# A change to a kernel

A Trainium2 kernel in Tile for eight cores. Each change is traced through the code before it is run; then its result is given, and at the end why.

## The inputs

From the reference program:

~~~python
D_MODEL = 1024
BATCH = 1
SEQ = 256
DEPTH = 2
GRID_W = 64
CTX_LEN = 256
N_MIXERS = 2
N_ATTN_LAYERS = (DEPTH + 1) // 2
N_LRU_LAYERS = DEPTH // 2
HEAD_DIM = 64
N_HEADS = 16
N_KV_HEADS = 4
GROUP = N_HEADS // N_KV_HEADS
WINDOW = 128
ATTN_BLOCK = 128
ROPE_THETA = 10000.0
D_RNN = 1280
LRU_BLOCKS = 16
LRU_BLOCK_W = D_RNN // LRU_BLOCKS
CONV_W = 4
CONV_LEFT = 2
LRU_C = 8.0
N_EXPERTS = 64
TOP_K = 8
N_GROUPS = 8
TOPK_GROUPS = 4
D_EXPERT = 256
ROUTED_SCALE = 2.5
MOE_BLOCK = 128
RMS_EPS = 1e-6
kernel_name = 'hybrid_swa_sink_rglru_moe_dit'
~~~

## The kernel

This version passes the check below. Parts that the changes do not touch are left out, as marked.

~~~python
import ml_dtypes
import numpy as np
import concourse.bass as bass
from concourse import mybir
BF = mybir.dt.bfloat16
F32 = mybir.dt.float32
I32 = mybir.dt.int32
AF = mybir.ActivationFunctionType
OP = mybir.AluOpType
AX = mybir.AxisListType
ALL = [list(range(8))]
CORES = ("core_a", "core_b", "hbm")
EPS = 1e-6
NEWTON = 0.703952253
SYNC = mybir.DependencyInfo(mybir.DependencyClass.Sync, mybir.DependencyReason.DATA)
# ... lines 16 to 18 left out
def input_shard_spec():
    return {
        "ada_w": (None, None, CORES),
# ... lines 22 to 25 left out
        "lru_conv_w": (None, None, CORES),
        "lru_conv_b": (None, CORES),
        "lru_wa": (None, None, CORES, None, None),
        "lru_wx": (None, None, CORES, None, None),
        "lru_ba": (None, None, CORES),
        "lru_bx": (None, None, CORES),
        "lru_lam": (None, None, CORES),
        "lru_w_out": (None, CORES, None),
    }
def _tables():
# ... lines 36 to 45 left out
    for T in (64, 32):
        n = (i // 16)[:, None] * T + np.arange(T // 16)[None, :] * 16 + (i % 16)[:, None]
        v = np.stack([0 * n, n // 64, n % 64, 0 * n + 1], axis=-1)
        tok.append(np.repeat(v[:, :, None, :], 8, axis=2).reshape(128, -1))
# ... lines 50 to 55 left out
def kernel(tc, ins, outs):
    nc = tc.nc
    pid = nc.partition_id()
# ... lines 59 to 62 left out
    with (
        tc.sbuf_pool(name="sb", bufs=1) as sb,
        tc.sbuf_pool(name="wt", bufs=1) as wt,
        tc.sbuf_pool(name="work", bufs=1) as wk,
        tc.psum_pool(name="psum", bufs=1) as pp,
    ):
        def ps(shape, dt=F32, tag="m", bufs=3):
            return pp.tile(shape, dt, tag=tag, bufs=bufs, name="ps_" + tag)
        cmb = sb.tile([128, 2, 8], BF, name="cmb")
        nc.sync.dma_start(out=cmb[:, 0], in_=ins["c"][0, :].rearrange("(p c) -> p c", c=8))
# ... lines 73 to 86 stand in the diff
        nc.sync.dma_start(out=X[:, 2:4], in_=ins["ctx"][0].rearrange("(i p) d -> p i d", p=128))
        load_ada(0)
        adab = sb.tile([1, 2, 768], BF, name="adab", tag="yb9")
        nc.scalar.dma_start(out=adab[:], in_=ins["ada_b"][:, :].rearrange("(o l) n -> o l n", o=1))
        rowsA = sb.tile([64, 128], BF, name="rowsA")
        nc.vector.memset(rowsA[:], 0.0)
        nc.scalar.dma_start(out=rowsA[0:16, :], in_=ins["norm1_g"][:, :].rearrange("l (c p) -> (l c) p", p=128))
        nc.scalar.dma_start(out=rowsA[16:32, :], in_=ins["norm2_g"][:, :].rearrange("l (c p) -> (l c) p", p=128))
        nc.scalar.dma_start(out=rowsA[32:40, :], in_=ins["final_g"][:].rearrange("(c p) -> c p", p=128))
        wqkv = ins["attn_w_qkv"][0].rearrange("(c p) n -> p c n", p=128)
        wq = sb.tile([128, 2, 8, 128], BF, name="wq", tag="xg", bufs=2)
        wk2 = sb.tile([128, 2, 8, 128], BF, name="wk2", tag="xg", bufs=2)
        wv = sb.tile([128, 8, 64], BF, name="wv", tag="PTb")
        kvh = pid // 2
        nc.sync.dma_start(out=wq[:, 0], in_=wqkv[:, :, bass.ds(pid * 128, 128)])
        nc.sync.dma_start(out=wk2[:, 0, :, 0:64], in_=wqkv[:, :, bass.ds(kvh * 64 + 1024, 64)])
        nc.sync.dma_start(out=wv[:], in_=wqkv[:, :, bass.ds(kvh * 64 + 1280, 64)])
        xo = sb.tile([64, 1024], BF, name="xo", tag="on")
        nc.sync.dma_start(out=xo[0:32, :], in_=ins["x"][0, bass.ds(pid * 32, 32), :])
# ... lines 106 to 118 stand in the diff
        nc.gpsimd.dma_start(out=sink[:], in_=ins["attn_sink"][0:1, bass.ds(pid * 2, 2)].to_broadcast([128, 2]))
        rbias = sb.tile([64, 2, 64], BF, name="rbias")
        nc.gpsimd.dma_start(out=rbias[:], in_=ins["moe_router_bias"][:, :].unsqueeze(0).to_broadcast([64, 2, 64]))
# ... lines 122 to 131 stand in the diff
        zrow = sb.tile([1, 512], BF, name="zrow")
        nc.vector.memset(zrow[:], 0.0)
        b4 = sb.tile([1, 4], BF, name="b4")
        nc.vector.memset(b4[:], 0.0)
        nc.vector.memset(b4[:, 0:2], 1.0)
        iota1 = sb.tile([128, 256], BF, name="iota1")
        nc.gpsimd.iota(iota1[:], [[1, 256]], base=1, channel_multiplier=0, allow_small_or_imprecise_dtypes=True)
        tok = [cm[:, 512:640].rearrange("p (t e k) -> p t e k", e=8, k=4), cm[:, 640:704].rearrange("p (t e k) -> p t e k", e=8, k=4)]
        iota8 = sb.tile([128, 8], F32, name="iota8")
# ... lines 141 to 144 left out
        nc.scalar.activation(th[:], cmb[:], AF.Tanh, scale=0.5)
        sc = sb.tile([128, 2, 8], F32, name="sc")
        nc.vector.scalar_tensor_tensor(out=sc[:], in0=th[:], scalar=1.0, in1=cmb[:], op0=OP.add, op1=OP.mult)
# ... lines 148 to 153 left out
        def ada_layer(l):
            pm = ps([128, 6, 4])
# ... lines 156 to 161 left out
            nc.vector.tensor_tensor(out=ml[:], in0=pm[:, :, 2:4], in1=ml[:], op=OP.add)
# ... lines 163 to 165 left out
            mods.append(mv)
            return trig
        def gather(dst, src):
            with tc.collective(replica_groups=ALL, shared_outs=[dst[:]], sems=1) as cc:
                (s,) = cc.sems
                inc = cc.remote_dma_broadcast_einops(dst[:], src, remote_sem=s, repeat="R p f -> S p R f")
                cc.wait_inc(s, inc, acquire=[dst[:]])
                return cc.last_trigger
        def alltoall(dst, src, pattern="R p S f -> S p R f"):
            with tc.collective(replica_groups=ALL, shared_outs=[dst[:]], sems=1) as cc:
                (s,) = cc.sems
                inc = cc.remote_dma_broadcast_einops(dst[:], src, remote_sem=s, rearrange=pattern)
                cc.wait_inc(s, inc, acquire=[dst[:]])
        def rsqrt(out, ms, shape, nm):
            y = wk.tile(shape, F32, name=nm + "y")
            t = wk.tile(shape, F32, name=nm + "t")
            nc.vector.tensor_scalar(out=t[:].bitcast(I32), in0=ms.bitcast(I32), scalar1=1, scalar2=None, op0=OP.logical_shift_right)
            nc.vector.tensor_scalar(out=y[:].bitcast(I32), in0=t[:].bitcast(I32), scalar1=-1.0, scalar2=float(0x5F1FFFF9), op0=OP.mult, op1=OP.add)
            for k, add, o in ((-1.0, 2.38924456, y[:]), (-0.5 * NEWTON * NEWTON, 1.5, out)):
                nc.vector.scalar_tensor_tensor(out=t[:], in0=y[:], scalar=k, in1=y[:], op0=OP.mult, op1=OP.mult)
                nc.vector.tensor_tensor(out=t[:], in0=t[:], in1=ms, op=OP.mult)
                nc.vector.scalar_tensor_tensor(out=o, in0=t[:], scalar=add, in1=y[:], op0=OP.add, op1=OP.mult)
        def amul(l, g0, s0, nm):
            A = sb.tile([128, 8, 2], F32, name=nm)
            nc.vector.scalar_tensor_tensor(out=A[:], in0=mods[l][:, 8 * s0:8 * s0 + 8, :], scalar=1.0,
                                           in1=colA[:, g0:g0 + 8].unsqueeze(2).to_broadcast([128, 8, 2]), op0=OP.add, op1=OP.mult)
            return A
        def bc(v, nv, n):
            return v.unsqueeze(3).to_broadcast([128, 8, nv, n])
        first = ada_layer(0)
        zt = sb.tile([128, 1024], BF, name="zt", tag="xb")
        nc.vector.memset(zt[:], 0.0)
        for l in range(2):
            for i in range(5 - 2 * l):
                d = nc.sync.dma_start(out=fd[l][128 * i:128 * i + 128, :], in_=zt[:])
# ... lines 201 to 212 stand in the diff
        for h in range(2):
            wo.append(wt.tile([128, 4, 1024], BF, tag="wgu", bufs=6, name=f"wo{h}"))
            load(wo[h], rows(ins["attn_w_o"][0])[:, 4 * h:4 * h + 4], 4, first)
# ... lines 216 to 225 stand in the diff
            t = wt.tile([128, 8, 512], BF, tag="wgu", bufs=6, name=f"wgu{l}_{e}")
            load(t[:, :, 0:256], rows(ins["moe_w_gate"][l, e]), n, after)
            load(t[:, :, 256:512], rows(ins["moe_w_up"][l, e]), n, after)
            wgu[l, e] = t
        def load_dn(l, e, after=None):
            t = wt.tile([128, 2, 1024], BF, tag="wdn", bufs=8, name=f"wdn{l}_{e}")
# ... lines 232 to 240 stand in the diff
        for e in range(3, 8):
            load_dn(0, e, first)
        load_gu(0, 3, 4)
# ... lines 244 to 250 stand in the diff
        load_dn(1, 1)
# ... lines 252 to 258 stand in the diff
            load_dn(1, 5 + e)
        load_gu(1, 3, 8)
        load_gu(1, 4, 8)
        ss = sb.tile([128, 4], F32, name="ss")
        xn = sb.tile([128, 4, 1024], BF, name="xn", tag="xn")
        xT = sb.tile([128, 8, 512], BF, name="xT", tag="fx")
        rs0 = sb.tile([128, 4], F32, name="rs0")
        for g in range(2):
            for i in (2 * g, 2 * g + 1):
                if i % 2:
                    nc.scalar.activation(xn[:, i], X[:, i], AF.Square, accum_out=ss[:, i:i + 1])
                else:
                    nc.vector.scalar_tensor_tensor(out=xn[:, i], in0=X[:, i], scalar=1.0, in1=X[:, i], op0=OP.mult, op1=OP.mult, accum_out=ss[:, i:i + 1])
            sg2 = ss[:, 2 * g:2 * g + 2]
            nc.vector.tensor_scalar(out=sg2, in0=sg2, scalar1=1024.0 * EPS, scalar2=None, op0=OP.add)
            rsqrt(rs0[:, 2 * g:2 * g + 2], sg2, [128, 2], f"r0{g}")
            for i in (2 * g, 2 * g + 1):
                nc.vector.tensor_scalar(out=xn[:, i], in0=X[:, i], scalar1=rs0[:, i:i + 1], scalar2=None, op0=OP.mult)
                pt = ps([128, 8, 128], BF, tag="t", bufs=2)
                for c in range(8):
                    nc.tensor.transpose(pt[:, c, :], xn[:, i, 128 * c:128 * c + 128], idb)
                (nc.scalar.copy if i % 2 else nc.vector.tensor_copy)(out=xT[:, :, 128 * i:128 * i + 128], in_=pt[:])
        pA = ps([128, 64], BF)
        nc.tensor.transpose(pA[:], rowsA[:], idb[0:64, 0:64])
# ... lines 283 to 287 left out
        pt = ps([128, 8, 64], BF, tag="t", bufs=2)
        for c in range(8):
            nc.tensor.transpose(pt[:, c, :], xo[:, 128 * c:128 * c + 128], idb[0:64, 0:64])
        nc.vector.tensor_copy(out=xr[:], in_=pt[:])
        nc.gpsimd.tensor_copy(out=wk2[:, 0, :, 64:128], in_=wk2[:, 0, :, 0:64])
        for w in (wk2, wq):
            wa = w[:, 0].rearrange("p c (b h k) -> p c b h k", h=2, k=16)
            wb_ = w[:, 1].rearrange("p c (b h k) -> p c b h k", h=2, k=16)
            if w is wq:
                nc.vector.tensor_scalar(out=wb_[:, :, :, 0, :], in0=wa[:, :, :, 1, :], scalar1=-1.0, scalar2=None, op0=OP.mult)
                nc.vector.tensor_copy(out=wb_[:, :, :, 1, :], in_=wa[:, :, :, 0, :])
            else:
                nc.scalar.activation(wb_[:, :, :, 0, :], wa[:, :, :, 1, :], AF.Copy, scale=-1.0)
                nc.scalar.copy(wb_[:, :, :, 1, :], wa[:, :, :, 0, :])
        A1 = amul(0, 0, 1, "A1_0")
        hT = sb.tile([128, 8, 512], BF, tag="hT", name="hT")
        for c in range(8):
            for v in range(2):
                dst, src = hT[:, c, 256 * v:256 * v + 256], xT[:, c, 256 * v:256 * v + 256]
                if c % 3 == 2:
                    nc.scalar.activation(dst, src, AF.Identity, scale=A1[:, c, v:v + 1], bias=mods[0][:, c, v:v + 1])
                else:
                    nc.vector.tensor_scalar(out=dst, in0=src, scalar1=A1[:, c, v:v + 1], scalar2=mods[0][:, c, v:v + 1], op0=OP.mult, op1=OP.add)
        qk = []
        for nm, w, tg in (("q", wq, "m"), ("k", wk2, "s")):
            pq = ps([128, 512], tag=tg, bufs=3 if tg == "m" else 2)
            pr = ps([128, 256], tag=tg, bufs=3 if tg == "m" else 2)
            for c in range(8):
                nc.tensor.matmul(pq[:], w[:, 0, c, :], hT[:, c, :], start=(c == 0), stop=(c == 7))
            for c in range(8):
                nc.tensor.matmul(pr[:], w[:, 1, c, :], hT[:, c, 0:256], start=(c == 0), stop=(c == 7))
            raw = sb.tile([128, 512], BF, name=nm + "raw", tag="Pb" if nm == "q" else "hn")
            t1 = wk.tile([128, 256], F32, name="rp1")
            t2 = wk.tile([128, 256], F32, name="rp2")
            nc.scalar.copy(raw[:, 256:512], pq[:, 256:512])
            nc.vector.tensor_tensor(out=t1[:], in0=pq[:, 0:256], in1=cs[:, 0, :], op=OP.mult)
            nc.vector.tensor_tensor(out=t2[:], in0=pr[:], in1=cs[:, 1, :], op=OP.mult)
            nc.vector.tensor_tensor(out=raw[:, 0:256], in0=t1[:], in1=t2[:], op=OP.add)
            qk.append(raw)
        qT, kT = qk
        vv = sb.tile([128, 4, 64], BF, name="vv")
        pv = ps([128, 4, 64], tag="t", bufs=2)
        for i in range(4):
            for c in range(8):
                nc.tensor.matmul(pv[:, i, :], hT[:, c, 128 * i:128 * i + 128], wv[:, c, :], start=(c == 0), stop=(c == 7))
        nc.scalar.copy(vv[:], pv[:])
        oT = sb.tile([128, 8, 64], BF, name="oT", tag="oT")
        Pall = sb.tile([128, 2, 1536], BF, name="Pall", tag="xn")
        for hh in range(2):
            hs = slice(64 * hh, 64 * hh + 64)
            st = wk.tile([128, 4, 4], F32, name="st", bufs=2)
            Pa = Pall[:, hh]
            Sc = ps([128, 2, 256]) if hh == 0 else pp.tile([128, 2, 256], F32, tag="f", bufs=1, name="Sc1")
            S4, P4 = [], []
            for u in range(4):
                if u < 2:
                    S = (ps([128, 512], tag="s", bufs=2) if hh == 0 else ps([128, 512]))[:]
                    P4.append(Pa[:, 512 * u:512 * u + 512])
                else:
                    S = Sc[:, u - 2]
                    P4.append(Pa[:, 512 + 256 * u:768 + 256 * u])
                k0, nk = (0, 512) if u < 2 else (256, 256)
                nc.tensor.matmul(S, qT[hs, 128 * u:128 * u + 128], kT[hs, k0:k0 + nk], start=True, stop=u >= 2)
                if u < 2:
                    mc = 128 if u == 0 else 0
                    nc.tensor.matmul(S[:, mc:mc + 128], idb, msk[:, 128 * u:128 * u + 128], start=False, stop=True)
                nc.vector.reduce_max(out=st[:, 0, u:u + 1], in_=S, axis=AX.X)
                S4.append(S)
            nc.vector.tensor_scalar(out=st[:, 0], in0=st[:, 0], scalar1=0.125, scalar2=sinkf[:, hh:hh + 1], op0=OP.mult, op1=OP.max)
            nc.vector.tensor_scalar(out=st[:, 1], in0=st[:, 0], scalar1=-1.0, scalar2=None, op0=OP.mult)
            for u in range(4):
                nc.scalar.activation(P4[u], S4[u], AF.Exp, scale=0.125, bias=st[:, 1, u:u + 1], accum_out=st[:, 2, u:u + 1])
            nc.scalar.activation(st[:, 3], st[:, 1], AF.Exp, bias=sinkf[:, hh:hh + 1])
            nc.vector.tensor_tensor(out=st[:, 2], in0=st[:, 2], in1=st[:, 3], op=OP.add)
            nc.vector.reciprocal(out=st[:, 2], in_=st[:, 2])
            for u in range(4):
# ... lines 364 to 367 left out
                pt = ps([128, 4, 128], BF, tag="t", bufs=2)
                for kc in range(n):
                    nc.tensor.transpose(pt[:, kc, :], P[:, 128 * kc:128 * kc + 128], idb)
                PT = wk.tile([128, 4, 128], BF, name="PT", bufs=3)
                (nc.vector.tensor_copy if u % 2 else nc.scalar.copy)(out=PT[:, 0:n], in_=pt[:, 0:n])
                po = ps([128, 128], tag="s", bufs=2)
                for kc in range(n):
                    nc.tensor.matmul(po[hs, :], vv[:, k0 // 128 + kc, :], PT[:, kc, :], start=(kc == 0), stop=(kc == n - 1))
                o0 = 0 if u < 2 else 32
                (nc.scalar.copy if u % 2 else nc.vector.tensor_copy)(out=oT[hs, 4 * (u % 2):4 * (u % 2) + 4, o0:o0 + 32], in_=po[hs, :].rearrange("p (a b) -> p a b", b=32))
        oR = sb.tile([128, 8, 64], BF, name="oR")
        alltoall(oR, oT[:])
        py = ps([128, 8, 64])
        for m in range(8):
            for r in range(8):
                nc.tensor.matmul(py[:, m, :], wo[r // 4][:, r % 4, 128 * m:128 * m + 128], oR[:, r, :], start=(r == 0), stop=(r == 7))
# ... lines 384 to 402 stand in the diff
            t = wk.tile([128, 8, T], F32, tag="rt", name="rt" + str(T))
            o = sb.tile([128, 8, T], F32, name=nm, tag="xa" if nm[:4] == "xmoe" else "x1")
            for h in range(2):
                c4 = slice(4 * h, 4 * h + 4)
                nc.vector.tensor_tensor(out=t[:, c4].rearrange("p c (v n) -> p c v n", v=nv), in0=y[:, c4].rearrange("p c (v n) -> p c v n", v=nv),
                                        in1=mods[l][:, 8 * gs + 4 * h:8 * gs + 4 * h + 4, 0:nv].unsqueeze(3).to_broadcast([128, 4, nv, n]), op=OP.mult)
                nc.vector.tensor_tensor(out=o[:, c4], in0=t[:, c4], in1=x_in[:, c4], op=OP.add)
            return o
        def norm(x, A, sh, nv, T, out):
            n = T // nv
            sq = wk.tile([128, 8, T], BF, tag="sq", name="sq" + str(T))
            pm = ps([128, T])
            for h in range(2):
                nc.scalar.activation(sq[:, 4 * h:4 * h + 4], x[:, 4 * h:4 * h + 4], AF.Square)
# ... lines 417 to 422 left out
            nc.vector.tensor_scalar(out=ms[:], in0=pm[:], scalar1=1024.0 * EPS, scalar2=None, op0=OP.add)
            rsqrt(r_[:], ms[:], [128, T], "rq" + str(T))
            rb = r_[:].unsqueeze(1).to_broadcast([128, 8, T])
            if sh is None:
# ... lines 427 to 429 left out
            nc.vector.tensor_tensor(out=out.rearrange("p c (v n) -> p c v n", v=nv), in0=xA[:].rearrange("p c (v n) -> p c v n", v=nv), in1=bc(sh, nv, n), op=OP.add)
        def one_block(l, xe, idx, wcol, wg, wd, C, nm):
            pt_ = ps([128, 8, C], BF, tag="t", bufs=2)
            for c in range(8):
                nc.tensor.transpose(pt_[:, c, :], xe[:, 128 * c:128 * c + 128], idb[0:C, 0:C])
            xt = wk.tile([128, 8, C], BF, name=f"xt{l}", tag="xt", bufs=2)
            nc.vector.tensor_copy(out=xt[:], in_=pt_[:])
            p_ = ps([128, 4, C], tag="s", bufs=2)
            for j in range(4):
                for c in range(8):
                    nc.tensor.matmul(p_[:, j, :], wg[:, c, 128 * j:128 * j + 128], xt[:, c, :], start=(c == 0), stop=(c == 7))
            sg_ = wk.tile([128, 2, C], BF, name="sge", bufs=2)
            nc.scalar.activation(sg_[:], p_[:, 0:2, :], AF.Silu)
            act = wk.tile([128, 2, C], BF, name="acte", bufs=3)
            nc.vector.tensor_tensor(out=act[:], in0=sg_[:], in1=p_[:, 2:4, :], op=OP.mult)
            y = wk.tile([C, 1024], BF, name=f"ye{l}", tag="ye", bufs=3)
            for h in range(2):
                q_ = ps([C, 512])
                for j in range(2):
                    nc.tensor.matmul(q_[:], act[:, j, :], wd[:, j, 512 * h:512 * h + 512], start=(j == 0), stop=(j == 1))
                if h == 0:
                    nc.scalar.activation(y[:, 0:512], q_[:], AF.Copy, scale=wcol)
                else:
                    nc.vector.tensor_scalar(out=y[:, 512:1024], in0=q_[:], scalar1=wcol, scalar2=None, op0=OP.mult)
            nc.gpsimd.indirect_dma_start(fd[l][:, :], bass.IndirectOffsetOnAxis(ap=idx, axis=0), y[:], None, compute_op=OP.add)
        def stage_load(l, e, stg):
            nc.gpsimd.dma_start(out=stg[0][:, :, 0:256], in_=ins["moe_w_gate"][l, bass.ds(e, 1)].rearrange("o (c p) n -> p (o c) n", p=128))
            nc.gpsimd.dma_start(out=stg[0][:, :, 256:512], in_=ins["moe_w_up"][l, bass.ds(e, 1)].rearrange("o (c p) n -> p (o c) n", p=128))
            nc.gpsimd.dma_start(out=stg[1][:], in_=ins["moe_w_down"][l, bass.ds(e, 1)].rearrange("o (c p) n -> p (o c) n", p=128))
        def slots(l, n, P, W4, C, nm):
            NT = 4 - 2 * l
            N = 128 * NT
            pm = ps([C, n, 4])
# ... lines 463 to 465 left out
            wsl = wk.tile([C, n], F32, name="wsl" + nm)
            ii = wk.tile([C, n], F32, name="ii" + nm)
            idx = wk.tile([C, n], I32, name="idx" + nm)
            m4 = wk.tile([C, n, 4], F32, name="m4" + nm)
            nc.vector.tensor_copy(out=m4[:], in_=pm[:])
            nc.vector.scalar_tensor_tensor(out=ii[:], in0=m4[:, :, 1], scalar=64.0, in1=m4[:, :, 2], op0=OP.mult, op1=OP.add)
            nc.vector.scalar_tensor_tensor(out=ii[:], in0=m4[:, :, 3], scalar=dsl[0:C, l, 0:1], in1=ii[:], op0=OP.mult, op1=OP.add)
            nc.vector.tensor_scalar(out=idx[:], in0=ii[:], scalar1=dsl[0:C, l, 1:2], scalar2=None, op0=OP.add)
            nc.vector.tensor_copy(out=wsl[:], in_=m4[:, :, 0])
            return idx, wsl
        def fetch(l, xe, idx):
            nc.gpsimd.indirect_dma_start(xe, None, hd[l][:, :], bass.IndirectOffsetOnAxis(ap=idx, axis=0))
        def moe(l, x_in, nv, T):
            N = 8 * T
            NT = N // 128
            C = CAP[l]
            stg = (sb.tile([128, 8, 512], BF, tag="fx", name=f"stgu{l}"), sb.tile([128, 2, 1024], BF, tag="xn", name=f"stgd{l}"))
# ... lines 483 to 485 left out
            hb16 = sb.tile([128, 8, T], BF, name=f"h2b{l}", tag="h2b0")
            nc.scalar.copy(hb16[:], h[:])
            pl = ps([T, 64])
# ... lines 489 to 491 left out
            nc.scalar.activation(sco[:], pl[:], AF.Tanh, scale=0.5)
            hn = sb.tile([T, 1024], BF, name=f"hn{l}", tag="hn")
            for i in range(2):
                pt_ = ps([T, 4, 128], BF, tag="t", bufs=2)
                for c in range(4):
                    nc.tensor.transpose(pt_[:, c, :], hb16[:, 4 * i + c, :], idb)
                nc.scalar.copy(hn[:, 512 * i:512 * i + 512], pt_[:].rearrange("t c p -> t (c p)"))
            nc.vector.tensor_scalar(out=sco[:], in0=sco[:], scalar1=0.5, scalar2=0.5, op0=OP.mult, op1=OP.add)
            se = wk.tile([T, 64], F32, name=f"se{l}")
            nc.vector.tensor_tensor(out=se[:], in0=sco[:], in1=rbias[0:T, l, :], op=OP.add)
# ... lines 502 to 505 left out
            nc.vector.tensor_tensor(out=gsc[:, 0, :], in0=g8[:, :, 0], in1=g8[:, :, 1], op=OP.add)
# ... lines 507 to 509 left out
            nc.vector.tensor_tensor(out=sev, in0=sev, in1=gsc[:, 2, :].unsqueeze(2).to_broadcast([T, 8, 8]), op=OP.add)
# ... lines 511 to 518 left out
            with tc.collective(replica_groups=ALL, shared_outs=[wr[:], hd[l][0:N, :]], sems=2) as cc:
                sw, sh = cc.sems
                iw = cc.remote_dma_broadcast_einops(wr[:], wn[:], remote_sem=sw, rearrange="R (t p) (S e) -> S (R p) t e", sizes={"p": 16, "e": 8})
                ih = cc.remote_dma_broadcast_einops(hd[l][0:N, :], hn[:], remote_sem=sh, repeat="R p f -> S (R p) f")
                cc.wait_inc(sw, iw, acquire=[wr[:]])
                cc.wait_inc(sh, ih, acquire=[hd[l][0:N, :]])
            pg = ps([128, 4, T])
# ... lines 526 to 539 left out
            pq = ps([128, NT + 1, 8])
# ... lines 541 to 551 left out
            P = sb.tile([128, NT, 8, C], BF, tag="X", name=f"P{l}")
            xes, blocks = [], []
            for g in range(2):
                xe = sb.tile([C, 4, 1024], BF, tag="xg", bufs=2, name=f"xe{l}{g}")
                for q in range(2):
# ... lines 557 to 561 left out
                    for e in range(2):
                        fetch(l, xe[:, 2 * q + e, :], idx[:, e:e + 1])
                        blocks.append((xe[:, 2 * q + e, :], idx[:, e:e + 1], wsl[:, e:e + 1], wgu[l, e0 + e], wdn[l, e0 + e]))
# ... lines 565 to 570 left out
            nc.vector.scalar_tensor_tensor(out=rem[:], in0=cnt[:], scalar=8.0, in1=iota8[:], op0=OP.mult, op1=OP.add)
            nc.vector.tensor_reduce(out=r1[:, 0:1], in_=rem[:], op=OP.max, axis=AX.X)
            nc.vector.tensor_scalar(out=hot[:], in0=rem[:], scalar1=r1[:, 0:1], scalar2=None, op0=OP.is_equal)
            nc.vector.scalar_tensor_tensor(out=rem[:], in0=hot[:], scalar=-float(C) if EXTRA[l] else 0.0, in1=cnt[:], op0=OP.mult, op1=OP.add)
            nc.vector.tensor_reduce(out=r1[:, 1:2], in_=rem[:], op=OP.max, axis=AX.X)
            nc.vector.tensor_scalar(out=ri[:, 0:1], in0=r1[:, 1:2], scalar1=float(C), scalar2=None, op0=OP.is_gt)
            hb_ = hot[:].unsqueeze(1).to_broadcast([128, NT, 8])
            def picked(pos1, w1, nm):
                Pb = sb.tile([128, NT, C], BF, tag="Pb", name="Pb" + nm)
                for t in range(NT):
                    nc.vector.tensor_scalar(out=Pb[:, t, :], in0=iota1[:, 0:C], scalar1=pos1[:, t:t + 1], scalar2=None, op0=OP.is_equal)
                Wb = wk.tile([128, NT, 4], BF, name="Wb" + nm)
                nc.vector.tensor_copy(out=Wb[:], in_=tok[l][:, :, 0, :])
                nc.vector.tensor_copy(out=Wb[:, :, 0], in_=w1[:])
                idx, wsl = slots(l, 1, lambda e, t: Pb[:, t, :], lambda e, t: Wb[:, t, :], C, nm)
                xb = sb.tile([C, 1024], BF, tag="xb", name="xb" + nm)
                fetch(l, xb[:], idx[:, 0:1])
                return xb[:], idx[:, 0:1], wsl[:, 0:1]
            if EXTRA[l]:
                nc.vector.tensor_tensor(out=rem[:], in0=hot[:], in1=iota8[:], op=OP.mult)
                nc.vector.tensor_reduce(out=r1[:, 2:3], in_=rem[:], op=OP.max, axis=AX.X)
# ... lines 592 to 597 left out
                nc.vector.tensor_reduce(out=pos9[:], in_=ph[:], op=OP.max, axis=AX.X)
                nc.vector.tensor_scalar(out=pos9[:], in0=pos9[:], scalar1=-float(C), scalar2=None, op0=OP.add)
# ... lines 600 to 602 left out
                nc.vector.tensor_reduce(out=w9[:], in_=wh[:], op=OP.max, axis=AX.X)
                blocks.append(picked(pos9, w9, f"9{l}") + stg)
            if l == 0:
                lru_cols.extend(lru_constants())
            for i, (xe, idx, wcol, wg, wd) in enumerate(blocks):
                if l == 0 and i == 8:
                    ada_layer(1)
                one_block(l, xe, idx, wcol, wg, wd, C, f"{l}_{i}")
            flag = nc.values_load(ri[0:1, 0:1], min_val=0, max_val=1)
            with tc.If(flag > 0):
# ... lines 613 to 615 left out
                if EXTRA[l]:
                    nc.vector.tensor_scalar(out=posf[:], in0=pos[:], scalar1=float(2 * C), scalar2=10000.0, op0=OP.is_le, op1=OP.mult)
                    nc.vector.tensor_tensor(out=posf[:], in0=posf[:], in1=hb_, op=OP.mult)
                    nc.vector.tensor_tensor(out=posf[:], in0=posf[:], in1=pos[:], op=OP.add)
                else:
                    nc.vector.tensor_copy(out=posf[:], in_=pos[:])
                for w in range(1, -(-N // C)):
                    with tc.For_i(0, 8, 1) as i:
                        stage_load(l, i, stg)
                        pw1 = wk.tile([128, NT], F32, name=f"pw1{l}")
                        nc.vector.tensor_scalar(out=pw1[:], in0=posf[:, :, bass.ds(i, 1)].rearrange("p t o -> p (t o)"), scalar1=-float(C * w), scalar2=None, op0=OP.add)
                        ww1 = wk.tile([128, NT], BF, name=f"ww1{l}")
                        nc.vector.tensor_copy(out=ww1[:], in_=wrf[:, :, bass.ds(i, 1)].rearrange("p t o -> p (t o)"))
                        one_block(l, *picked(pw1, ww1, f"f{l}"), *stg, C, f"f{l}")
            rcv = [sb.tile([128, T // 16, 512], BF, name=f"rcv{l}{half}", tag="xg", bufs=2) for half in range(2)]
            with tc.collective(replica_groups=ALL, shared_outs=[v[:] for v in rcv], sems=2) as cc:
                incs = [cc.remote_dma_broadcast_einops(rcv[half][:], fd[l][0:N, 512 * half:512 * half + 512], remote_sem=cc.sems[half],
                                                       rearrange="R (S t p) f -> S (R p) t f", sizes={"p": 16}) for half in range(2)]
# ... lines 634 to 637 left out
                    nc.tensor.matmul(pf[:, m, 16 * t:16 * t + 16], rcv[m // 4][:, t, 128 * (m % 4):128 * (m % 4) + 128], sel16, start=False, stop=(m == 7 and t == T // 16 - 1))
            return resid(x_in, pf[:], l, 5, nv, T, f"xmoe{l}")
        lru_cols = []
        x1 = resid(xr[:], py[:], 0, 2, 2, 64, "x1")
        x2 = moe(0, x1[:], 2, 64)
        for e in range(5, 8):
            load_gu(1, e, 4)
        colB, hk, nhk, hb = lru_cols
# ... lines 646 to 728 stand in the diff
        for r in range(8):
            nc.tensor.matmul(py2[:].rearrange("p m t -> p (m t)"), idb, yrcv[:, r, :], start=(r == 0), stop=(r == 7))
        x3 = resid(x2[:, :, 0:32], py2[:], 1, 2, 1, 32, "x3")
        x4 = moe(1, x3[:], 1, 32)
        fb = sb.tile([128, 8, 32], BF, name="fb")
        norm(x4[:], colA[:, 32:40].unsqueeze(2), None, 1, 32, fb[:])
        pt = ps([32, 8, 128], BF, tag="t", bufs=2)
        for c in range(8):
            nc.tensor.transpose(pt[:, c, :], fb[:, c, :], idb)
        on = sb.tile([32, 1024], BF, name="on")
        nc.vector.tensor_copy(out=on[:], in_=pt[:].rearrange("p c t -> p (c t)"))
        og = [sb.tile([32, 8, 512], BF, name=f"og{h}", tag="X" if h else "xn") for h in range(2)]
        with tc.collective(replica_groups=ALL, shared_outs=[v[:] for v in og], sems=2) as cc:
            incs = [cc.remote_dma_broadcast_einops(og[h][:], on[:, 512 * h:512 * h + 512], remote_sem=cc.sems[h], repeat="R p f -> S p R f") for h in range(2)]
# ... lines 743 to 746 left out
~~~

## The check

Each version is built for the chip and then run in the instruction-level simulator with its race detector on. The run must end, and the outputs must be finite and agree with the reference within bounds. A version can fail by a data race, a semaphore race, a deadlock, NaN or inf, wrong values, a read of memory that it has not written, or a refusal by the build. The simulator fills memory that was never written with NaN and refuses most reads of bytes that still belong to an earlier tile. Tile gives a tile its slot at its first write; tiles of one tag take their slots in the order in which the code first writes them, while other ready work may be reordered; a deadlock over slots is found when the kernel is built. The race detector takes semaphore waits and drains, with what follows from them, as order. Queue order serves between TensorE's matmuls and transposes, except in the row-tile case below; on another engine it does not order a compute instruction's write after an earlier compute instruction's read, whatever the distance. It also counts as data races, when nothing orders them, two engines on one PSUM bank and 32-partition quadrant, reads included; two matmuls from different row tiles of one tiling mode into one bank and quadrant; and two Pool instructions in which different Q7 cores both read or both write the same 16 partitions, the cores being counted from each operand's start partition. A wait on an engine's compute instruction covers its earlier compute instructions. Most reads of SBUF or PSUM bytes last written under another tensor's name are refused, padding included.

## Change 1, to the kernel above

~~~diff
--- before.py
+++ after.py
@@ -73,14 +73,22 @@
         nc.scalar.dma_start(out=cmb[:, 1], in_=ins["c_ctx"][:].rearrange("(p c) -> p c", c=8))
         cm = sb.tile([128, 720], BF, name="cm")
         nc.scalar.dma_start(out=cm[:], in_=cm_d[:, :])
+        def load(dst, src, n, after=None):
+            k = dst.shape[1] // n
+            for i in range(n):
+                d = nc.sync.dma_start(out=dst[:, k * i:k * i + k], in_=src[:, k * i:k * i + k])
+                if after is not None:
+                    tc.add_manual_dep(d.ins, after.ins.name, SYNC, reason="the exchange goes first")
         ada = [[], []]
-        def load_ada(l, after=None):
+        def load_ada(l):
             for h in range(2):
                 t = wt.tile([128, 4, 768], BF, tag="wgu", bufs=6, name=f"ada{l}{h}")
-                for i in range(2):
-                    d = nc.sync.dma_start(out=t[:, 2 * i:2 * i + 2], in_=ins["ada_w"][l].rearrange("(p c) n -> p c n", c=8)[:, 4 * h + 2 * i:4 * h + 2 * i + 2])
-                    if after is not None:
-                        tc.add_manual_dep(d.ins, after.ins.name, SYNC, reason="the exchange goes first")
+                src = ins["ada_w"][l].rearrange("(p c) n -> p c n", c=8)[:, 4 * h:4 * h + 4]
+                if l == 0:
+                    load(t, src, 2)
+                else:
+                    for i in range(3):
+                        load(t[:, :, 256 * i:256 * i + 256], src[:, :, 256 * i:256 * i + 256], 4)
                 ada[l].append(t)
         X = sb.tile([128, 4, 1024], BF, name="X", tag="X")
         nc.sync.dma_start(out=X[:, 0:2], in_=ins["x"][0].rearrange("(i p) d -> p i d", p=128))
@@ -106,13 +114,17 @@
         nc.sync.dma_start(out=xo[32:64, :], in_=ins["ctx"][0, bass.ds(pid * 32, 32), :])
         cs = sb.tile([128, 2, 256], F32, name="cs", tag="gel")
         nc.sync.dma_start(out=cs[:], in_=cs_d.rearrange("a p t -> p a t"))
-        rowsB = sb.tile([32, 80], BF, name="rowsB")
+        rowsB = sb.tile([24, 128], BF, name="rowsB")
         nc.vector.memset(rowsB[:], 0.0)
-        nc.gpsimd.dma_start(out=rowsB[18:22, :], in_=ins["lru_lam"][0].rearrange("d (n c) -> (d n) c", c=80))
-        nc.gpsimd.dma_start(out=rowsB[0:8, :], in_=ins["lru_conv_w"][0].rearrange("j (n c) -> (j n) c", c=80))
-        nc.gpsimd.dma_start(out=rowsB[8:10, :], in_=ins["lru_conv_b"][0].rearrange("(n c) -> n c", c=80))
-        nc.gpsimd.dma_start(out=rowsB[10:14, :], in_=ins["lru_ba"][0].rearrange("d (n c) -> (d n) c", c=80))
-        nc.gpsimd.dma_start(out=rowsB[14:18, :], in_=ins["lru_bx"][0].rearrange("d (n c) -> (d n) c", c=80))
+        for q in range(2):
+            nc.gpsimd.dma_start(out=rowsB[16:20, 32 * q:32 * q + 32], in_=ins["lru_conv_w"][0][:, 128:160])
+            nc.gpsimd.dma_start(out=rowsB[20:21, 32 * q:32 * q + 32], in_=ins["lru_conv_b"][0:1, 128:160])
+        nc.gpsimd.dma_start(out=rowsB[0:4, :], in_=ins["lru_conv_w"][0][:, 0:128])
+        nc.gpsimd.dma_start(out=rowsB[4:5, :], in_=ins["lru_conv_b"][0:1, 0:128])
+        for k, nm in ((5, "lru_ba"), (6, "lru_bx"), (7, "lru_lam")):
+            for d in range(2):
+                nc.gpsimd.dma_start(out=rowsB[8 * d + k:8 * d + k + 1, :], in_=ins[nm][0, d:d + 1, 0:128])
+            nc.gpsimd.dma_start(out=rowsB[16 + k:17 + k, 0:64].rearrange("o (d c) -> o d c", d=2), in_=ins[nm][0:1, :, 128:160])
         dsl = sb.tile([128, 2, 2], F32, name="dsl")
         nc.gpsimd.dma_start(out=dsl[:], in_=ds_d.rearrange("p (l k) -> p l k", l=2))
         sink = sb.tile([128, 2], BF, name="sink")
@@ -122,10 +134,13 @@
         rwb = sb.tile([128, 2, 8, 64], BF, name="rwb", tag="xb")
         for l in range(2):
             nc.gpsimd.dma_start(out=rwb[:, l], in_=ins["moe_router_w"][l].rearrange("(c p) n -> p c n", p=128))
-        wgate = sb.tile([80, 2, 2, 2, 80], BF, name="wgate")
-        for d in range(2):
-            nc.gpsimd.dma_start(out=wgate[:, 0, d], in_=ins["lru_wa"][0, d].rearrange("n c e -> c n e"))
-            nc.gpsimd.dma_start(out=wgate[:, 1, d], in_=ins["lru_wx"][0, d].rearrange("n c e -> c n e"))
+        wgate = sb.tile([128, 2, 2, 2, 160], BF, name="wgate")
+        nc.gpsimd.memset(wgate[:], 0.0)
+        for g, nm in enumerate(("lru_wa", "lru_wx")):
+            w = ins[nm][0].rearrange("d n c e -> n c d e")
+            nc.gpsimd.dma_start(out=wgate[0:80, 0, g, :, 0:80], in_=w[0])
+            nc.gpsimd.dma_start(out=wgate[80:128, 0, g, :, 80:160], in_=w[1, 0:48])
+            nc.gpsimd.dma_start(out=wgate[0:32, 1, g, :, 80:160], in_=w[1, 48:80])
         idb, msk, tri, sel16 = cm[:, 0:128], cm[:, 128:384], cm[:, 384:512], cm[:, 704:720]
         ones = sb.tile([128, 128], BF, name="ones")
         nc.vector.memset(ones[:], 1.0)
@@ -201,12 +216,6 @@
                 tc.add_manual_dep(d.ins, first.ins.name, SYNC, reason="the exchange goes first")
             d = nc.sync.dma_start(out=hd[l][512 - 256 * l:640 - 256 * l, :], in_=zt[:])
             tc.add_manual_dep(d.ins, first.ins.name, SYNC, reason="the exchange goes first")
-        def load(dst, src, n, after=None):
-            k = dst.shape[1] // n
-            for i in range(n):
-                d = nc.sync.dma_start(out=dst[:, k * i:k * i + k], in_=src[:, k * i:k * i + k])
-                if after is not None:
-                    tc.add_manual_dep(d.ins, after.ins.name, SYNC, reason="the exchange goes first")
         def rows(w):
             return w.rearrange("(c p) n -> p c n", p=128)
         wo = []
@@ -216,10 +225,10 @@
         sgu, sdn = [], []
         for l in range(2):
             sdn.append(wt.tile([128, 2, 1024], BF, tag="sdn", bufs=1, name=f"sdn{l}"))
-        def load_shared(l, after=None):
+        def load_shared(l, n, after=None):
             sgu.append(wt.tile([128, 8, 512], BF, tag="wgu", bufs=6, name=f"sgu{l}"))
-            load(sgu[l][:, :, 0:256], rows(ins["shared_w_gate"][l]), 2, after)
-            load(sgu[l][:, :, 256:512], rows(ins["shared_w_up"][l]), 2, after)
+            load(sgu[l][:, :, 0:256], rows(ins["shared_w_gate"][l]), n, after)
+            load(sgu[l][:, :, 256:512], rows(ins["shared_w_up"][l]), n, after)
             load(sdn[l], rows(ins["shared_w_down"][l]), 2, after)
         wgu, wdn = {}, {}
         def load_gu(l, e, n, after=None):
@@ -232,9 +241,9 @@
             for h in range(2):
                 load(t[:, :, 512 * h:512 * h + 512], rows(ins["moe_w_down"][l, e])[:, :, 512 * h:512 * h + 512], 2, after)
             wdn[l, e] = t
-        load_shared(0, first)
+        load_shared(0, 2, first)
         win = wt.tile([128, 8, 2, 160], BF, name="win")
-        wout = wt.tile([80, 2, 1024], BF, name="wout")
+        wout = wt.tile([128, 2, 1024], BF, name="wout")
         for e in range(3):
             load_gu(0, e, 4, first)
             load_dn(0, e, first)
@@ -244,7 +253,9 @@
         load_gu(0, 4, 4)
         for g in range(2):
             load(win[:, :, g], rows(ins["lru_w_in"][0])[:, :, bass.ds(pid * 160 + 1280 * g, 160)], 2, first)
-        load(wout, ins["lru_w_out"][0].rearrange("(n c) d -> c n d", c=80), 1, first)
+        nc.sync.dma_start(out=wout[:, 0, :], in_=ins["lru_w_out"][0][0:128, :])
+        for q in range(2):
+            nc.sync.dma_start(out=wout[32 * q:32 * q + 32, 1, :], in_=ins["lru_w_out"][0][128:160, :])
         for e in range(5, 8):
             load_gu(0, e, 8)
         load_dn(1, 0)
@@ -252,7 +263,7 @@
         load_ada(1)
         load_dn(1, 2)
         load_dn(1, 3)
-        load_shared(1)
+        load_shared(1, 8)
         load_dn(1, 4)
         for e in range(3):
             load_gu(1, e, 8)
@@ -384,19 +395,19 @@
         rw = sb.tile([128, 2, 8, 64], F32, name="rw")
         nc.gpsimd.tensor_copy(out=rw[:], in_=rwb[:])
         def lru_constants():
-            pB = ps([80, 32], BF)
-            nc.tensor.transpose(pB[:], rowsB[:], idb[0:32, 0:32])
-            colB = sb.tile([80, 22], F32, name="colB")
-            nc.vector.tensor_copy(out=colB[:], in_=pB[:, 0:22])
-            kk = sb.tile([80, 4], F32, name="kk")
-            nc.scalar.activation(kk[:], colB[:, 18:22], AF.Exp, scale=-1.0)
+            pB = ps([128, 24], BF)
+            nc.tensor.transpose(pB[:], rowsB[:], idb[0:24, 0:24])
+            colB = sb.tile([128, 3, 8], F32, name="colB")
+            nc.vector.tensor_copy(out=colB[:], in_=pB[:].rearrange("p (t k) -> p t k", k=8))
+            kk = sb.tile([128, 3], F32, name="kk")
+            nc.scalar.activation(kk[:], colB[:, :, 7], AF.Exp, scale=-1.0)
             nc.scalar.activation(kk[:], kk[:], AF.Ln, bias=1.0)
-            hk = sb.tile([80, 4], F32, name="hk")
-            nhk = sb.tile([80, 4], F32, name="nhk")
+            hk = sb.tile([128, 3], F32, name="hk")
+            nhk = sb.tile([128, 3], F32, name="nhk")
             nc.vector.tensor_scalar(out=hk[:], in0=kk[:], scalar1=-4.0, scalar2=None, op0=OP.mult)
             nc.vector.tensor_scalar(out=nhk[:], in0=kk[:], scalar1=4.0, scalar2=None, op0=OP.mult)
-            hb = sb.tile([80, 8], F32, name="hb")
-            nc.vector.tensor_scalar(out=hb[:], in0=colB[:, 10:18], scalar1=0.5, scalar2=None, op0=OP.mult)
+            hb = sb.tile([128, 3, 2], F32, name="hb")
+            nc.vector.tensor_scalar(out=hb[:], in0=colB[:, :, 5:7], scalar1=0.5, scalar2=None, op0=OP.mult)
             return colB, hk, nhk, hb
         def resid(x_in, y, l, gs, nv, T, nm):
             n = T // nv
@@ -646,83 +657,84 @@
         A1b = amul(1, 8, 1, "A1_1")
         hb16 = sb.tile([128, 8, 64], BF, name="h1b", tag="h2b0")
         norm(x2[:], A1b[:], mods[1][:, 0:8, :], 2, 64, hb16[:])
+        warm = wk.tile([1, 1], F32, name="warm")
+        nc.scalar.activation(warm[:], hb16[0:1, 0, 0:1], AF.Exp)
         hall = sb.tile([128, 8, 512], BF, tag="hT", name="hall_l")
         gather(hall, hb16[:].rearrange("p c t -> p (c t)"))
         hv = hall[:].rearrange("p r (c t) -> p c r t", t=64)
-        gel = sb.tile([80, 2, 256], F32, name="gel")
-        uf = sb.tile([80, 2, 2, 256], F32, name="uf", tag="fx")
-        ub = sb.tile([80, 2, 512], BF, name="ub", tag="hn")
-        for n in range(2):
-            pg = ps([80, 8, 32])
-            for c in range(8):
-                nc.tensor.matmul(pg[:], win[:, c, 0, 80 * n:80 * n + 80], hv[:, c, :, 0:32], start=(c == 0), stop=(c == 7))
-            pu = ps([80, 2, 256], tag="s", bufs=2)
+        NR = (128, 64)
+        def wcol(c, g, i):
+            return win[:, c, g, 0:128] if i == 0 else win[:, c, g, 128:160].unsqueeze(1).to_broadcast([128, 2, 32])
+        uf = sb.tile([128, 2, 2, 256], F32, name="uf", tag="fx")
+        ub = sb.tile([128, 2, 512], BF, name="ub", tag="hn")
+        for i, R in enumerate(NR):
+            pu = ps([128, 2, 256], tag="s", bufs=2)
             for sgm in range(2):
                 for c in range(8):
-                    nc.tensor.matmul(pu[:, sgm, :].rearrange("p (r t) -> p r t", t=32), win[:, c, 1, 80 * n:80 * n + 80], hv[:, c, :, 32 * sgm:32 * sgm + 32], start=(c == 0), stop=(c == 7))
-            nc.scalar.activation(uf[:, n], pu[:], AF.Identity, scale=colB[:, 4 + n:5 + n], bias=colB[:, 8 + n:9 + n])
+                    nc.tensor.matmul(pu[0:R, sgm, :].rearrange("p (r t) -> p r t", t=32), wcol(c, 1, i), hv[:, c, :, 32 * sgm:32 * sgm + 32], start=(c == 0), stop=(c == 7))
+            nc.scalar.activation(uf[0:R, i], pu[0:R], AF.Identity, scale=colB[0:R, 2 * i, 2:3], bias=colB[0:R, 2 * i, 4:5])
             for j, o in ((0, -2), (1, -1), (3, 1)):
                 a, b = max(0, -o), 256 - max(0, o)
-                nc.vector.scalar_tensor_tensor(out=uf[:, n, :, a:b], in0=pu[:, :, a + o:b + o], scalar=colB[:, 2 * j + n:2 * j + n + 1],
-                                               in1=uf[:, n, :, a:b], op0=OP.mult, op1=OP.add)
-            nc.gpsimd.tensor_copy(out=ub[:, n, :], in_=uf[:, n].rearrange("p s t -> p (s t)"))
-            pgf = pg[:].rearrange("p r t -> p (r t)")
-            g2 = wk.tile([80, 256], F32, name="g2")
-            g3 = wk.tile([80, 256], F32, name="g3")
-            nc.scalar.activation(g2[:], pgf, AF.Square)
-            nc.vector.tensor_scalar(out=g2[:], in0=g2[:], scalar1=0.044715, scalar2=1.0, op0=OP.mult, op1=OP.add)
-            nc.vector.tensor_tensor(out=g3[:], in0=g2[:], in1=pgf, op=OP.mult)
-            nc.scalar.activation(g3[:], g3[:], AF.Tanh, scale=0.7978845608028654)
-            nc.vector.scalar_tensor_tensor(out=gel[:, n, :], in0=g3[:], scalar=1.0, in1=pgf, op0=OP.add, op1=OP.mult)
-        hs = {}
-        tra = sb.tile([80, 4, 512], F32, tag="xg", bufs=2, name="tra")
-        tia = sb.tile([80, 4, 512], F32, tag="xg", bufs=2, name="tia")
-        parts = []
-        aaf = sb.tile([80, 4, 512], F32, name="aaf", tag="X")
-        vvf = sb.tile([80, 4, 512], F32, name="vvf", tag="xn")
-        hhf = sb.tile([80, 4, 512], F32, name="hhf", tag="hT")
-        for n in range(2):
-            uff = uf[:, n].rearrange("p s t -> p (s t)")
-            for d in range(2):
-                i4 = 2 * d + n
-                pr = ps([80, 512], tag="t", bufs=2)
-                nc.tensor.matmul(pr[:], wgate[:, 0, d, n, :], ub[:, n, :], start=True, stop=True)
-                pi = ps([80, 512], tag="s", bufs=2)
-                nc.tensor.matmul(pi[:], wgate[:, 1, d, n, :], ub[:, n, :], start=True, stop=True)
-                tr = tra[:, i4]
-                ti = tia[:, i4]
-                nc.scalar.activation(tr, pr[:], AF.Tanh, scale=0.5, bias=hb[:, i4:i4 + 1])
-                nc.scalar.activation(ti, pi[:], AF.Tanh, scale=0.5, bias=hb[:, 4 + i4:5 + i4])
-                aa = aaf[:, i4, :]
-                nc.scalar.activation(aa, tr, AF.Exp, scale=hk[:, i4:i4 + 1], bias=hk[:, i4:i4 + 1])
-                nc.scalar.activation(tr, tr, AF.Tanh, scale=nhk[:, i4:i4 + 1], bias=nhk[:, i4:i4 + 1])
-                vv_ = vvf[:, i4, :]
-                nc.vector.tensor_tensor(out=vv_, in0=aa, in1=aa, op=OP.mult)
-                nc.vector.scalar_tensor_tensor(out=vv_, in0=vv_, scalar=1.0, in1=tr, op0=OP.add, op1=OP.mult)
-                nc.vector.scalar_tensor_tensor(out=ti, in0=ti, scalar=1.0, in1=uff, op0=OP.add, op1=OP.mult)
-                parts.append((n, d, aa, ti, vv_))
-        for n, d, aa, ti, vv_ in parts:
-            i4 = 2 * d + n
-            nc.scalar.activation(vv_, vv_, AF.Sqrt)
+                nc.vector.scalar_tensor_tensor(out=uf[0:R, i, :, a:b], in0=pu[0:R, :, a + o:b + o], scalar=colB[0:R, 2 * i, j:j + 1],
+                                               in1=uf[0:R, i, :, a:b], op0=OP.mult, op1=OP.add)
+            nc.scalar.copy(ub[0:R, i, :], uf[0:R, i].rearrange("p s t -> p (s t)"))
+        ROWS = (128, 128, 64)
+        tra = sb.tile([128, 3, 512], F32, tag="xg", bufs=2, name="tra")
+        tia = sb.tile([128, 3, 512], F32, tag="xg", bufs=2, name="tia")
+        aaf = sb.tile([128, 3, 512], F32, name="aaf", tag="X")
+        vvf = sb.tile([128, 3, 512], F32, name="vvf", tag="xn")
+        hhf = sb.tile([128, 3, 512], F32, name="hhf", tag="hT")
+        for k, R in enumerate(ROWS):
+            tr, ti, aa, vv_ = tra[0:R, k], tia[0:R, k], aaf[0:R, k], vvf[0:R, k]
+            pg2 = []
+            for g in range(2):
+                p_ = ps([128, 512], tag="t" if g else "s", bufs=2)
+                for q, K in enumerate((128, 32)):
+                    w = wgate[0:K, q, g, k, 0:128] if k < 2 else wgate[0:K, q, g, :, 128:160]
+                    nc.tensor.matmul(p_[0:R, :], w, ub[0:K, q, :], start=(q == 0), stop=(q == 1))
+                pg2.append(p_)
+            nc.scalar.activation(tr, pg2[0][0:R], AF.Tanh, scale=0.5, bias=hb[0:R, k, 0:1])
+            nc.scalar.activation(aa, tr, AF.Exp, scale=hk[0:R, k:k + 1], bias=hk[0:R, k:k + 1])
+            nc.scalar.activation(ti, pg2[1][0:R], AF.Tanh, scale=0.5, bias=hb[0:R, k, 1:2])
+            last = nc.scalar.activation(tr, tr, AF.Tanh, scale=nhk[0:R, k:k + 1], bias=nhk[0:R, k:k + 1])
+            nc.gpsimd.tensor_tensor(out=vv_, in0=aa, in1=aa, op=OP.mult)
+            nc.vector.scalar_tensor_tensor(out=ti, in0=ti, scalar=1.0, in1=uf[0:R, k // 2].rearrange("p s t -> p (s t)"), op0=OP.add, op1=OP.mult)
+            nc.vector.scalar_tensor_tensor(out=vv_, in0=vv_, scalar=1.0, in1=tr, op0=OP.add, op1=OP.mult)
+        gel = sb.tile([128, 2, 256], F32, name="gel")
+        for i, R in enumerate(NR):
+            pg = ps([128, 8, 32])
+            for c in range(8):
+                nc.tensor.matmul(pg[0:R], wcol(c, 0, i), hv[:, c, :, 0:32], start=(c == 0), stop=(c == 7))
+            g1 = wk.tile([128, 256], F32, name="g1")
+            g2 = wk.tile([128, 256], F32, name="g2")
+            nc.scalar.copy(g1[0:R], pg[0:R].rearrange("p r t -> p (r t)"))
+            nc.gpsimd.tensor_tensor(out=g2[0:R], in0=g1[0:R], in1=g1[0:R], op=OP.mult)
+            nc.gpsimd.tensor_scalar(out=g2[0:R], in0=g2[0:R], scalar1=0.044715, scalar2=1.0, op0=OP.mult, op1=OP.add)
+            nc.gpsimd.tensor_tensor(out=g2[0:R], in0=g2[0:R], in1=g1[0:R], op=OP.mult)
+            last = nc.scalar.activation(g2[0:R], g2[0:R], AF.Tanh, scale=0.7978845608028654)
+            nc.vector.scalar_tensor_tensor(out=gel[0:R, i, :], in0=g2[0:R], scalar=1.0, in1=g1[0:R], op0=OP.add, op1=OP.mult)
+        for k, R in enumerate(ROWS):
+            ti, aa, vv_, hh = tia[0:R, k], aaf[0:R, k], vvf[0:R, k], hhf[0:R, k]
+            d = nc.scalar.activation(vv_, vv_, AF.Sqrt)
+            tc.add_manual_dep(d.ins, last.ins.name, SYNC, reason="one change of the function table")
             nc.vector.scalar_tensor_tensor(out=ti, in0=vv_, scalar=0.5, in1=ti, op0=OP.mult, op1=OP.mult)
-            hh = hhf[:, i4, :]
-            if d == 0:
-                nc.vector.tensor_tensor_scan(out=hh[:, 256:512], data0=aa[:, 256:512], data1=ti[:, 256:512], initial=0.0, op0=OP.mult, op1=OP.add)
-                nc.vector.tensor_tensor_scan(out=hh[:, 0:256], data0=aa[:, 0:256], data1=ti[:, 0:256], initial=hh[:, 511:512], op0=OP.mult, op1=OP.add)
-            else:
-                nc.vector.tensor_tensor_scan(out=hh[:, ::-1], data0=aa[:, ::-1], data1=ti[:, ::-1], initial=0.0, op0=OP.mult, op1=OP.add)
-            hs[n, d] = hh
-        yb = sb.tile([80, 2, 256], BF, name="yb", tag="oT")
-        for n in range(2):
-            t = wk.tile([80, 256], F32, name="hsum")
-            nc.vector.tensor_tensor(out=t[:], in0=hs[n, 0][:, 0:256], in1=hs[n, 1][:, 0:256], op=OP.add)
-            nc.vector.scalar_tensor_tensor(out=yb[:, n, :], in0=t[:], scalar=0.5, in1=gel[:, n, :], op0=OP.mult, op1=OP.mult)
+            fw, bw = ((slice(0, 128), None), (None, slice(0, 128)), (slice(0, 32), slice(32, 64)))[k]
+            if fw is not None:
+                nc.vector.tensor_tensor_scan(out=hh[fw, 256:512], data0=aa[fw, 256:512], data1=ti[fw, 256:512], initial=0.0, op0=OP.mult, op1=OP.add)
+                nc.vector.tensor_tensor_scan(out=hh[fw, 0:256], data0=aa[fw, 0:256], data1=ti[fw, 0:256], initial=hh[fw, 511:512], op0=OP.mult, op1=OP.add)
+            if bw is not None:
+                nc.vector.tensor_tensor_scan(out=hh[bw, ::-1], data0=aa[bw, ::-1], data1=ti[bw, ::-1], initial=0.0, op0=OP.mult, op1=OP.add)
+        yb = sb.tile([128, 2, 256], BF, name="yb", tag="oT")
+        t = wk.tile([128, 256], F32, name="hsum")
+        nc.vector.tensor_tensor(out=t[:], in0=hhf[:, 0, 0:256], in1=hhf[:, 1, 0:256], op=OP.add)
+        nc.vector.scalar_tensor_tensor(out=yb[:, 0, :], in0=t[:], scalar=0.5, in1=gel[:, 0, :], op0=OP.mult, op1=OP.mult)
+        nc.vector.scalar_tensor_tensor(out=yb[0:64, 1, :], in0=hhf[0:64, 2, 0:256], scalar=0.5, in1=gel[0:64, 1, :], op0=OP.mult, op1=OP.mult)
         ysnd = sb.tile([128, 8, 8, 32], BF, name="ysnd", tag="X")
         for m in range(8):
             p_ = ps([128, 8, 32])
-            for n in range(2):
-                nc.tensor.matmul(p_[:].rearrange("p r t -> p (r t)"), wout[:, n, 128 * m:128 * m + 128], yb[:, n, :], start=(n == 0), stop=(n == 1))
-            nc.any.tensor_copy(out=ysnd[:, :, m, :], in_=p_[:])
+            for i, R in enumerate(NR):
+                nc.tensor.matmul(p_[:].rearrange("p r t -> p (r t)"), wout[0:R, i, 128 * m:128 * m + 128], yb[0:R, i, :], start=(i == 0), stop=(i == 1))
+            (nc.vector.tensor_copy if m % 2 else nc.scalar.copy)(out=ysnd[:, :, m, :], in_=p_[:])
         yrcv = sb.tile([128, 8, 256], BF, name="yrcv", tag="hT")
         alltoall(yrcv, ysnd[:].rearrange("p s m t -> p s (m t)"))
         py2 = ps([128, 8, 32])
~~~

### Trace

1. Hunks in order.
   - `load` moves up. `load_ada` uses it, and layer 1 splits into three column thirds (tag `wgu`).
   - `rowsB` goes from [32, 80] to [24, 128], with new DMAs.
   - `wgate` goes from [80, 2, 2, 2, 80] to [128, 2, 2, 2, 160], with a Pool memset and six DMAs.
   - `load_shared` gains `n`.
   - `wout` goes from 80 to 128 partitions, loaded by three DMAs that carry no `first`.
   - `lru_constants` gets tiles of three columns groups.
   - The recurrent layer goes from 2×80 channels to 128 + 2×32. This touches tags `fx`, `hn`, `xg`, `X`, `xn`, `hT`, `gel`, `oT` and PSUM tags `m`, `s`, `t`. A `warm` activation and Pool arithmetic are added.

2. Loads. For layer 0, `load(t, src, 2)` has k = 4 // 2 = 2 and covers 0:2 and 2:4. For layer 1, each [128, 4, 256] view has k = 1, trips 0 to 3, columns 0, 256, 512. All 768 columns are filled. `load_shared(0, 2, first)` binds `n=2, after=first`, and `load_shared(1, 8)` has k = 1. `load` stands above `load_ada(0)`, so the name exists. Does the first-write order on `wgu` change? No call of `load_ada`, `load_shared` or `load_gu` changes place; only pieces per tile change. `wout` has its own tag and waits on no slot, so dropping `first` removes only the wait that puts the exchange first.

3. `rowsB`. Each core holds 160 channels.
   - Rows 0–3 are conv taps, 4 the conv bias, and 5, 6, 7 are ba, bx, lam for d=0.
   - Rows 13, 14, 15 are the same for d=1.
   - Rows 16–19 and 20 hold the 32-channel tail twice (q=0, 1); rows 21–23 hold d=0 in columns 0:32 and d=1 in 32:64.
   Do rows 8–12 and columns 64:128 of the last group hold NaN? `nc.vector.memset(rowsB[:], 0.0)` fills them first, so they are zero. The transpose takes [24, 128] with `idb[0:24, 0:24]` and gives [128, 24] in BF. An even unit-step run that starts on a 4-byte boundary keeps PE transpose elements in place, as the Trainium skill's PSUM page requires.

4. Constants. `colB[p, t, k]` follows row 8t+k. `colB[:, :, 7]` is lam and `5:7` are the gate biases, so `hb[:, k, 0:1]` is ba and `1:2` is bx. The convolution reads group `2 * i`: i=0 gives group 0, i=1 gives group 2. Tap 2 is the activation's scale, 4 its bias, and taps 0, 1, 3 come from `j:j + 1`. This matches the old `2*j+n` indexing.

5. `wgate`. Channels 0–79 are block 0; channels 80–127 are `w[1, 0:48]`; channels 128–159 are `w[1, 48:80]`. The last two write output columns 80:160. The remaining entries need to be zero: the Pool memset writes the whole tile before the DMAs, and Tile orders those overlapping writes. For k=0, 1 the outputs are 0:128, with K=128 from q=0 plus K=32 from q=1. For k=2, `[:, 128:160]` over both d gives 64 outputs, d-major, which fits partitions 0–31 forward and 32–63 backward.

6. Is a three-dimensional or zero-step stationary operand legal? `wcol(c, 1, 1)` is [128, 2, 32] with step 0, and the k=2 weight is [K, 2, 32]. Partitions come from dim 0, and later dims are element steps, which the Trainium skill's SBUF page allows for compute operands in general. The output has 64 partitions, equal to 2×32. The skill names no ban on a zero step in a read. The builder's treatment is not printed, so some risk remains.

7. Row tiles: K=128 then K=32 accumulate into one bank, and `wout` uses K=128 then K=64. Are these two row tiles of one tiling mode? K=32 and K=128 are different modes, and every short matmul here starts at partition 0, so no two different row tiles of one mode meet. Queue order then serves between these TensorE writes. Each pair has `start` only on q=0 or i=0, so the second matmul adds. In `pu` the sgm=1 start clears bits of the bank only after sgm=0's group is complete.

8. Unwritten rows. In i=1 only 0:64 of `uf`, `ub` and `gel` is written. Reads: `uf[0:R, k // 2]` with k=2 reads 0:64 of segment 1; `ub[0:32, 1]` lies inside; `gel[0:64, 1]` and `hhf[0:64, 2]` also. `wout[0:64, 1]` is filled by q=0 and 1. The `pg`, `pu` and gate PSUM reads all use `0:R`. Nothing outside is read.

9. Scans. k=0 runs forward on 0:128, columns 256:512 then 0:256 with `initial=hh[fw, 511:512]`. k=1 runs backward through `::-1`. k=2 runs forward on 0:32 and backward on 32:64; in the latter both inputs start at partition 32, one quadrant, so the Vector quadrant hang condition does not arise. Each scan's column of `aa` and `ti` is written earlier for all R rows.

10. Values. `ti` = (tanh+1)·u, `vv_` = (1+a²)·tanh, then the Sqrt and 0.5, as before. The gate is tanh of 0.798·x·(1+0.0447x²), then (tanh+1)·x. The main `yb` adds the two directions. The tail instead multiplies each direction by duplicated `gel` rows, and `wout` sums the two halves with the same weights. The arithmetic agrees.

11. Slots. `hhf` shares `hT` with `hall`. Is `hall` still needed when `hhf` is first written? Its last readers are the `pg` matmuls, written before the first scan; `hhf` takes its slot only at that scan. On `xg`, `tra` is written first, then `tia`. On `X`, `xn` and `fx` the order is as before. `ysnd` and `yrcv` follow the last reads of `aaf` and `hhf`. In PSUM, `s` and `t` each rotate two banks, and the gate tiles there are freed by ACT's tanh reads; no later tile is needed to free an earlier one.

12. Pool. `aa * aa` and the `g1`/`g2` chain read and write only SBUF, all from partition 0, so each Q7 core keeps its own 16 partitions. `g1` comes out of PSUM through ACT, so Pool never reads PSUM. Tile places the waits, including for the in-place `g2` operations and for `tr`, rewritten after the Exp reads it.

13. ACT and space. The Sqrt's manual dependency names `last`, the i=1 Tanh traced earlier, so there is no cycle. `warm` takes Exp of a normalised value and is never read. Space grows mostly by `wgate`, 1280 to 2560 bytes per partition; `g1` takes the place of `g3`. The growth is small.

14. Weighing: no certain fault follows. The riskiest new access is the shared `hT` slot and the partial rows; the `pg` loop standing before the scans and `yb[0:64, 1, :]` close them. The stationary operand's shape is the main remaining doubt. The forecast is a pass.

Verdict before the run: it passes the check (chance of passing: 81 in 100).

### Result

The version was refused by the build.

~~~text
AssertionError: matmul: the stationary operand (lhsT) lowers to [[2560, 128], [0, 2], [1, 32]], which must be a [K, M] pattern with exactly one free dimension (got 3 dims including the partition dim); slice or rearrange lhsT so its free dims merge (the compiler back end: "RHS AP can only have one free dimension")
~~~

## Why change 1 failed

Another version passed the same check. Against the failing version (the hunks that bear on the fault; 3 others are left out):

~~~diff
--- before.py
+++ after.py
@@ -134,13 +134,17 @@
         rwb = sb.tile([128, 2, 8, 64], BF, name="rwb", tag="xb")
         for l in range(2):
             nc.gpsimd.dma_start(out=rwb[:, l], in_=ins["moe_router_w"][l].rearrange("(c p) n -> p c n", p=128))
-        wgate = sb.tile([128, 2, 2, 2, 160], BF, name="wgate")
+        wgate = sb.tile([128, 2, 2, 320], BF, name="wgate")
         nc.gpsimd.memset(wgate[:], 0.0)
         for g, nm in enumerate(("lru_wa", "lru_wx")):
             w = ins[nm][0].rearrange("d n c e -> n c d e")
-            nc.gpsimd.dma_start(out=wgate[0:80, 0, g, :, 0:80], in_=w[0])
-            nc.gpsimd.dma_start(out=wgate[80:128, 0, g, :, 80:160], in_=w[1, 0:48])
-            nc.gpsimd.dma_start(out=wgate[0:32, 1, g, :, 80:160], in_=w[1, 48:80])
+            wa = wgate[:, :, g, 0:256].rearrange("p q (d c) -> p q d c", d=2)
+            wb = wgate[:, :, g, 256:320].rearrange("p q (d c) -> p q d c", d=2)
+            nc.gpsimd.dma_start(out=wa[0:80, 0, :, 0:80], in_=w[0])
+            nc.gpsimd.dma_start(out=wa[80:128, 0, :, 80:128], in_=w[1, 0:48, :, 0:48])
+            nc.gpsimd.dma_start(out=wb[80:128, 0], in_=w[1, 0:48, :, 48:80])
+            nc.gpsimd.dma_start(out=wa[0:32, 1, :, 80:128], in_=w[1, 48:80, :, 0:48])
+            nc.gpsimd.dma_start(out=wb[0:32, 1], in_=w[1, 48:80, :, 48:80])
         idb, msk, tri, sel16 = cm[:, 0:128], cm[:, 128:384], cm[:, 384:512], cm[:, 704:720]
         ones = sb.tile([128, 128], BF, name="ones")
         nc.vector.memset(ones[:], 1.0)
@@ -242,7 +246,7 @@
                 load(t[:, :, 512 * h:512 * h + 512], rows(ins["moe_w_down"][l, e])[:, :, 512 * h:512 * h + 512], 2, after)
             wdn[l, e] = t
         load_shared(0, 2, first)
-        win = wt.tile([128, 8, 2, 160], BF, name="win")
+        win = wt.tile([128, 8, 2, 192], BF, name="win")
         wout = wt.tile([128, 2, 1024], BF, name="wout")
         for e in range(3):
             load_gu(0, e, 4, first)
@@ -252,7 +256,8 @@
         load_gu(0, 3, 4)
         load_gu(0, 4, 4)
         for g in range(2):
-            load(win[:, :, g], rows(ins["lru_w_in"][0])[:, :, bass.ds(pid * 160 + 1280 * g, 160)], 2, first)
+            load(win[:, :, g, 0:160], rows(ins["lru_w_in"][0])[:, :, bass.ds(pid * 160 + 1280 * g, 160)], 2, first)
+            load(win[:, :, g, 160:192], rows(ins["lru_w_in"][0])[:, :, bass.ds(pid * 160 + 1280 * g + 128, 32)], 1, first)
         nc.sync.dma_start(out=wout[:, 0, :], in_=ins["lru_w_out"][0][0:128, :])
         for q in range(2):
             nc.sync.dma_start(out=wout[32 * q:32 * q + 32, 1, :], in_=ins["lru_w_out"][0][128:160, :])
@@ -664,7 +669,7 @@
         hv = hall[:].rearrange("p r (c t) -> p c r t", t=64)
         NR = (128, 64)
         def wcol(c, g, i):
-            return win[:, c, g, 0:128] if i == 0 else win[:, c, g, 128:160].unsqueeze(1).to_broadcast([128, 2, 32])
+            return win[:, c, g, 128 * i:128 * i + NR[i]]
         uf = sb.tile([128, 2, 2, 256], F32, name="uf", tag="fx")
         ub = sb.tile([128, 2, 512], BF, name="ub", tag="hn")
         for i, R in enumerate(NR):
@@ -690,7 +695,7 @@
             for g in range(2):
                 p_ = ps([128, 512], tag="t" if g else "s", bufs=2)
                 for q, K in enumerate((128, 32)):
-                    w = wgate[0:K, q, g, k, 0:128] if k < 2 else wgate[0:K, q, g, :, 128:160]
+                    w = wgate[0:K, q, g, 128 * k:128 * k + R]
                     nc.tensor.matmul(p_[0:R, :], w, ub[0:K, q, :], start=(q == 0), stop=(q == 1))
                 pg2.append(p_)
             nc.scalar.activation(tr, pg2[0][0:R], AF.Tanh, scale=0.5, bias=hb[0:R, k, 0:1])
~~~

The rule comes from the message: a matmul's stationary operand must lower to `[K, M]` with exactly one free dimension.

The refused pattern is `[[2560, 128], [0, 2], [1, 32]]`. A partition step of 2560 is the row of `win`, 8 × 2 × 160 elements; a `wgate` row is 1280. So the source is `wcol` with i = 1: `win[:, c, g, 128:160].unsqueeze(1).to_broadcast([128, 2, 32])`. In the order of the code, the first such matmul is in the `pu` loop, which calls `wcol(c, 1, i)` before any other use. The steps 0 and 1 cannot merge, so two free dimensions remain.

A second operand breaks the same rule: `wgate[0:K, q, g, :, 128:160]`, steps 160 and 1 with counts 2 and 32. They would merge only if the outer step were 32. That refusal was not run, because the build stopped earlier.

The repair cures both. `win` grows to 192 columns, and an extra `load` writes the 32 tail channels again at 160:192, so `win[:, c, g, 128 * i:128 * i + NR[i]]` is one run of 64. `wgate` is laid out with 320 columns, the two directions' tails adjacent at 256:320, so `wgate[0:K, q, g, 128 * k:128 * k + R]` is one run too. The duplication moves from the access pattern into stored bytes, with the same intended weights.

On a chip. The build refuses this version, so no program exists and nothing reaches a chip.

The trace in hindsight. Step 6 reached the right operands and kept "some risk remains", but weighed that risk too lightly. It took "later dims are element steps, which the Trainium skill's SBUF page allows for compute operands in general" and "The skill names no ban on a zero step in a read" as enough. That page describes how compute operands address memory. The step asked about three dimensions as well as a zero step, but did not separate the two. The count of free dimensions decides, so the `wgate` operand with step 160 breaks the same rule without any zero step.

The code offered a hint: every printed stationary operand before the change, such as `win[:, c, 1, 80 * n:80 * n + 80]` and `wgate[:, 0, d, n, :]`, has one free dimension, while several appear only in moving operands such as `hv[:, c, :, 0:32]`.

Step 14 named this shape "the main remaining doubt" yet forecast a pass. Its "no certain fault follows" is false, and it ranked the shared `hT` slot and the partial rows as the riskiest access, neither of which the build's message concerns.

To carry over. When a change gives a matmul a sliced or broadcast stationary operand, write out its [step, count] list and check that everything after the partition merges into one free dimension. A multi-dimensional moving operand that passes says nothing about `lhsT`.
